# A change to a kernel

A Trainium2 kernel in raw Bass. Each change is traced through the code before it is run; then its result is given, and at the end why.

## The inputs

From the reference program:

~~~python
D_MODEL = 2048
BATCH = 1
SEQ = 256
DEPTH = 1
PLE_DIM = 256
ATTN_HEADS = 8
ATTN_HEAD_DIM = 128
ATTN_WIDTH = ATTN_HEADS * ATTN_HEAD_DIM
MOBA_BLOCK = 256
MOBA_TOPK = 3
MOBA_Q_BLOCK = 128
REL_BUCKETS = 32
REL_MAX_DISTANCE = 128
SSM_D_INNER = D_MODEL
SSM_HEAD_DIM = 64
SSM_HEADS = SSM_D_INNER // SSM_HEAD_DIM
SSM_GROUPS = 4
SSM_STATE = 128
SSM_CONV = 4
SSM_CHUNK = 256
SSM_CONV_DIM = SSM_D_INNER + 2 * SSM_GROUPS * SSM_STATE
SC_WIDTH = D_MODEL // 2
SC_CONV = 3
N_BRANCHES = 3
D_FF = 4 * D_MODEL
IN_PROJ_WIDTH = 3 * ATTN_WIDTH + SSM_D_INNER + SSM_CONV_DIM + SSM_HEADS + 3 * SC_WIDTH + N_BRANCHES * D_MODEL
NORM_EPS = 1e-6
NEG_INF = -1e30
kernel_name = "hybrid_moba_ssd_shortconv_trunk"
_drawn_inputs = setup_inputs
def setup_inputs(seed: int = 0) -> dict:
    key = jax.random.key(seed)
    ks = jax.random.split(key, 32)
    def w(k, fan_in, fan_out):
        return jax.random.normal(k, (DEPTH, fan_in, fan_out), jnp.float32) * fan_in ** -0.5
    def gain(k, width):
        return 1.0 + 0.05 * jax.random.normal(k, (DEPTH, width), jnp.float32)
    u = jax.random.uniform(ks[8], (DEPTH, SSM_HEADS), jnp.float32)
    dt0 = jnp.exp(u * (math.log(0.1) - math.log(0.001)) + math.log(0.001))
    return {
        "x": jax.random.normal(ks[0], (BATCH, SEQ, D_MODEL), jnp.float32),
        "p": jax.random.normal(ks[1], (DEPTH, BATCH, SEQ, PLE_DIM), jnp.float32),
        "rel_bias": 0.5 * jax.random.normal(ks[2], (REL_BUCKETS, ATTN_HEADS), jnp.float32),
        "g_mix_pre": gain(ks[3], D_MODEL),
        "w_in": w(ks[4], D_MODEL, IN_PROJ_WIDTH),
        "ssm_conv_w": jax.random.normal(ks[5], (DEPTH, SSM_CONV, SSM_CONV_DIM), jnp.float32) * SSM_CONV ** -0.5,
        "ssm_conv_b": 0.01 * jax.random.normal(ks[6], (DEPTH, SSM_CONV_DIM), jnp.float32),
        "ssm_dt_bias": dt0 + jnp.log(-jnp.expm1(-dt0)),
        "ssm_a_log": jnp.log(jax.random.uniform(ks[9], (DEPTH, SSM_HEADS), jnp.float32, 1.0, 16.0)),
        "ssm_d": 1.0 + 0.1 * jax.random.normal(ks[10], (DEPTH, SSM_HEADS), jnp.float32),
        "ssm_norm_g": gain(ks[11], SSM_D_INNER),
        "sc_conv_w": jax.random.normal(ks[12], (DEPTH, SC_CONV, SC_WIDTH), jnp.float32) * SC_CONV ** -0.5,
        "w_br_attn": w(ks[13], ATTN_WIDTH, D_MODEL),
        "w_br_ssm": w(ks[14], SSM_D_INNER, D_MODEL),
        "w_br_conv": w(ks[15], SC_WIDTH, D_MODEL),
        "w_out": w(ks[16], D_MODEL, D_MODEL),
        "g_mix_post": gain(ks[17], D_MODEL),
        "g_mlp_pre": gain(ks[18], D_MODEL),
        "w_mlp_up": w(ks[19], D_MODEL, D_FF),
        "w_mlp_down": w(ks[20], D_FF, D_MODEL),
        "g_mlp_post": gain(ks[21], D_MODEL),
        "g_ple_pre": gain(ks[22], D_MODEL),
        "w_ple_gate": w(ks[23], D_MODEL, D_MODEL),
        "w_ple_proj": w(ks[24], PLE_DIM, D_MODEL),
        "g_ple_post": gain(ks[25], D_MODEL),
    }
def setup_inputs(seed=0):
    import zlib
    import numpy as np
    out = dict(_drawn_inputs(seed))
    spreads = {}
    factors = {'ssm_conv_b': 8.0, 'g_ple_pre': 5.77}
    for name, (base, spread) in spreads.items():
        noise = np.random.default_rng([zlib.crc32(name.encode()), seed]).standard_normal(out[name].shape)
        drawn = base * np.exp(spread * noise) if base else spread * noise
        out[name] = __import__('jax').numpy.asarray(drawn.astype(out[name].dtype))
    for name, factor in factors.items():
        out[name] = (out[name] * factor).astype(out[name].dtype)
    return out
~~~

## The kernel

This version passes the check below. Parts that the changes do not touch are left out, as marked.

~~~python
from contextlib import ExitStack
import numpy as np
import concourse.bass as bass
from concourse import mybir
F32 = mybir.dt.float32
F32R = mybir.dt.float32r
ALU = mybir.AluOpType
ACT = mybir.ActivationFunctionType
AX = mybir.AxisListType
ds = bass.ds
P = 128
T = 256
D = 2048
DT = D // P
HEADS, BUCKETS = 8, 32
GROUPS, GROUP_HEADS, HEAD_DIM = 4, 8, 64
SSM_HEADS = GROUPS * GROUP_HEADS
EPS = 1e-6
MASKED = -1e30
CAUSAL = T + P
SLOTS = 4
LEAD = SLOTS - 1
BLOCK = 4
STAGES = [
# ... lines 25 to 27 left out
    ("ga", 48, 16),
    ("gc", 48, 16),
# ... lines 30 to 42 stand in the diff
_u = _b = 0
for _name, _units, _blocks in STAGES:
    UNIT0[_name], BLOCK0[_name] = _u, _b
# ... lines 46 to 53 left out
def bucket_starts():
    n = np.arange(T)
    nf = np.maximum(n, 1).astype(np.float32)
    half = BUCKETS // 2
# ... lines 58 to 61 left out
def build(nc, wstream, x_in, p_in, consts_in, heads_in, rel_in, out):
# ... lines 63 to 65 left out
    def place(name, shape, dt=F32, where=None):
        size = 4 * int(np.prod(shape[1:]))
        if where is None:
            where = at[0]
            at[0] += (size + 31) // 32 * 32
        return nc.alloc_sbuf_tensor_at(name, shape, dt, offset=where)
    def region(kib):
        where = at[0]
# ... lines 74 to 78 left out
    xT = place("x_T", [P, DT, T])
    act1 = place("act1", [P, DT, 2, T], F32R)
# ... lines 81 to 89 left out
    ones = place("ones", [P, P])
    pT = place("p_T", [P, 2, T])
    p_act = place("p_act", [P, 2, 2, T], F32R)
    dt_raw = place("dt_raw", [SSM_HEADS, T])
    head_consts = place("head_consts", [SSM_HEADS, 2])
    w1 = region(16)
    merged = place("merged", [P, DT, T], where=w1)
# ... lines 97 to 100 left out
    v_h = place("v_h", [P, T], where=w1 + 12288)
    v_tok = place("v_tok", [P, 2, P], where=w1 + 13312)
# ... lines 103 to 108 stand in the diff
    w3 = region(48)
    y_att = place("y_att", [P, 8, 2, T], F32R, where=w3)
    conv = place("conv", [P, 32, T], where=w3 + 16384)
    bc = place("bc", [P, 8, T], where=w3 + 16384)
    cb = place("cb", [P, GROUPS, CAUSAL], where=w3)
# ... lines 114 to 117 left out
    decay = place("decay", [P, 4, CAUSAL], where=t0)
    group_sq = place("group_sq", [P, 4, T], where=t0)
# ... lines 120 to 132 left out
    act3 = place("act3", [P, DT, 2, T], F32R, where=w3)
    emb = place("emb", [P, DT, T], where=w3 + 32768)
    rel = place("rel", [HEADS, BUCKETS], where=w3)
# ... lines 136 to 138 left out
    with ctx:
        def sem(name):
            return ctx.enter_context(nc.semaphore(name))
        ps = ctx.enter_context(nc.psum_tensor("ps", [P, 8, 512], F32))
        pair = [ps[:, 2 * g:2 * g + 2, :] for g in range(2)]
        bank = [ps[:, i, :] for i in range(8)]
        w_loaded = [sem(f"w_loaded{s}") for s in range(SLOTS)]
        hi_ready, lo_ready, unit_done = sem("hi_ready"), sem("lo_ready"), sem("unit_done")
        right_copied, block_done = sem("right_copied"), sem("block_done")
        x_loaded = [sem(f"x_loaded{i}") for i in range(4)]
        p_loaded, consts_loaded = sem("p_loaded"), sem("consts_loaded")
# ... lines 150 to 155 stand in the diff
        normed, normed_hi, normed_lo = sem("normed"), sem("normed_hi"), sem("normed_lo")
        o_normed = sem("o_normed")
        x_updated, x_updated_pool = sem("x_updated"), sem("x_updated_pool")
        head_staged, scores_done = sem("head_staged"), sem("scores_done")
        logits_ready, negmax_ready, exp_ready = sem("logits_ready"), sem("negmax_ready"), sem("exp_ready")
        denom_inv, probs_ready, probsT_done = sem("denom_inv"), sem("probs_ready"), sem("probsT_done")
        probsT_copied, v_tok_ready = sem("probsT_copied"), sem("v_tok_ready")
        pv_done, y_att_hi = sem("pv_done"), sem("y_att_hi")
        sc_product, sc_taps, sc_gated, sc_hi = sem("sc_product"), sem("sc_taps"), sem("sc_gated"), sem("sc_hi")
        gate_ready, branch_summed, branch_gated = sem("gate_ready"), sem("branch_summed"), sem("branch_gated")
        merged_hi = sem("merged_hi")
        dt_summed, bc_taps, bc_ready, cb_done, cb_masked = (
            sem("dt_summed"), sem("bc_taps"), sem("bc_ready"), sem("cb_done"), sem("cb_masked"))
# ... lines 169 to 175 stand in the diff
        group_var, group_std_ready, group_rs = sem("group_var"), sem("group_std_ready"), sem("group_rs")
        y_normed, y_ssm_hi, y_ssm_lo = sem("y_normed"), sem("y_ssm_hi"), sem("y_ssm_lo")
        p_hi, p_split = sem("p_hi"), sem("p_split")
        up_summed, hidden_hi, down_summed = sem("up_summed"), sem("hidden_hi"), sem("down_summed")
        merged_zero, ple_summed, ple_gate, out_stored = (
            sem("merged_zero"), sem("ple_summed"), sem("ple_gate"), sem("out_stored"))
# ... lines 182 to 184 left out
        ON_POOL = (1, 3, 5)
# ... lines 186 to 210 left out
        def _(act):
            def split_hi(e, c):
                s = c % SLOTS
                act.wait_ge(w_loaded[s], e * 4 + 16 * (c // SLOTS + 1))
                if c >= SLOTS or not isinstance(e, int):
                    act.wait_ge(unit_done, e + (c + 1 - SLOTS))
                act.activation(whi[:, s, :], raw[:, s, :], ACT.Copy).then_inc(hi_ready, 1)
            def step(e, c):
                if isinstance(e, int) and e + c + LEAD >= UNITS:
                    return
                split_hi(e, c + LEAD)
            def copy_right(ue, uc, be, bc_):
                g = bc_ % 2
                act.wait_ge(unit_done, ue + (uc + 1))
                if bc_ >= 2 or not isinstance(be, int):
                    act.wait_ge(block_done, be + (bc_ - 1))
                act.activation(right[:, g], pair[g][:, :, T:2 * T], ACT.Copy).then_inc(right_copied, 1)
# ... lines 228 to 240 stand in the diff
                act.wait_ge(var_ready, r + 1)
# ... lines 242 to 247 left out
            def first_pair(k, U, B, finish=None):
                for c in range(8):
# ... lines 250 to 252 left out
                    if c >= 6:
                        copy_right(0, U + c, 0, B + c - 6)
                        if finish:
                            finish(c - 6)
# ... lines 257 to 274 stand in the diff
                    step(it * 8, c)
                    if c % 4 == 3:
                        copy_right(it * 8, c, it * 2, c // 4)
# ... lines 278 to 318 left out
            for c in range(8):
# ... lines 320 to 323 left out
                if c == 1:
                    act.wait_ge(soft_dve, 1)
                    act.activation(s_exp[:, :], s_abs[:, :], ACT.Exp).then_inc(soft_act, 1)
                    act.activation(ah[:, :], head_consts[:, 1:2], ACT.Exp).then_inc(soft_act, 1)
# ... lines 328 to 332 left out
            def group_std(g):
                act.wait_ge(group_var, g + 1)
                act.activation(rg[:, :], rg[:, :], ACT.Sqrt).then_inc(group_std_ready, 1)
            def group_hi(g):
                act.wait_ge(y_normed, g + 1)
                act.activation(act2[:, ds(g * 4, 4), 0, :], z[:, :, :], ACT.Copy).then_inc(y_ssm_hi, 1)
# ... lines 339 to 383 stand in the diff
                        copy_right(it * 16, U + c, it * 4, B + c // 4)
# ... lines 385 to 390 stand in the diff
            def emb_unit(i):
                U, B = UNIT0[f"emb{i}"], BLOCK0[f"emb{i}"]
# ... lines 393 to 410 stand in the diff
            std(2)
            def hidden(be, b):
                act.wait_ge(block_done, be + (BLOCK0["mlp"] + b + 1))
                act.activation(act2[:, 2 * b:2 * b + 2, 0, :], ev[:, b % 2], ACT.Copy).then_inc(hidden_hi, 1)
            def quarter(e, be, first=False, last=False):
# ... lines 416 to 422 left out
                for b in range(8, 16):
# ... lines 424 to 426 left out
                    if last:
                        act.wait_ge(block_done, be + BLOCK0["mlp"] + b + 1)
                        square(1, b - 8, merged[:, 2 * (b - 8):2 * (b - 8) + 2])
            quarter(0, 0, first=True)
# ... lines 431 to 437 stand in the diff
            std(4)
            U, B = UNIT0["ple"], BLOCK0["ple"]
            def gated(b):
                act.wait_ge(ple_summed, b + 1)
                act.activation(ev[:, b % 2], ev[:, b % 2], ACT.Sigmoid).then_inc(ple_gate, 1)
                act.wait_ge(block_done, B + b + 1)
# ... lines 444 to 452 left out
        def _(dve):
            def split_lo(e, c):
                s = c % SLOTS
                dve.wait_ge(hi_ready, e + (c + 1))
                dve.tensor_tensor(wlo[:, s, :], raw[:, s, :], whi[:, s, :], ALU.subtract)\
                   .then_inc(lo_ready, 1)
            def step(e, c):
                if isinstance(e, int) and e + c + LEAD >= UNITS:
                    return
                split_lo(e, c + LEAD)
            def sum_to(dst, be, bc_, signal):
                g = bc_ % 2
                dve.wait_ge(right_copied, be + (bc_ + 1))
                dve.tensor_tensor(dst, pair[g][:, :, 0:T], right[:, g], ALU.add).then_inc(signal, 1)
# ... lines 467 to 474 stand in the diff
                   .then_inc(var_ready, 1)
# ... lines 476 to 479 left out
            def norm_x(k, gain, j):
# ... lines 481 to 488 left out
                for b in (2 * j, 2 * j + 1):
                    dve.wait_ge(normed_hi, 8 * k + b + 1)
                    dve.tensor_tensor(act1[:, 2 * b:2 * b + 2, 1, :], ev[:, b % 2],
                                      act1[:, 2 * b:2 * b + 2, 0, :], ALU.subtract).then_inc(normed_lo, 1)
            def first_pair(k, gain, U, finish):
# ... lines 494 to 499 stand in the diff
                            dve.wait_ge(normed_lo, 8 * k + 8)
                        finish(c - 6)
            def add_normed(k, gain):
                for b in range(8):
                    for t in range(2):
                        i = dve.scalar_tensor_tensor(
                            merged[:, 2 * b + t, :], merged[:, 2 * b + t, :],
                            consts[:, gain + 2 * b + t:gain + 2 * b + t + 1], rs[:, :], ALU.mult, ALU.mult)
                    i.then_inc(o_normed, 1)
                    if b not in ON_POOL:
# ... lines 510 to 522 stand in the diff
                for c in range(8):
                    step(it * 8, U + c)
# ... lines 525 to 688 left out
            def segments(g, half):
                dve.wait_ge(a_rows_loaded[half], g * 16 + 16)
                for i in range(4):
# ... lines 692 to 694 left out
                    ins = dve.tensor_scalar(decay[:, i, T:CAUSAL], a_rows[:, h, P:T],
                                            a_tok[:, 1, ds(g * 8 + h, 1)], 0.0, ALU.subtract, ALU.min)
                ins.then_inc(seg_ready, 1)
            def mix(g, half):
# ... lines 699 to 705 stand in the diff
                          g * 4 + t, k, xs_taps if t == 3 else None)
            def group_variance(g):
                dve.wait_ge(group_summed, g + 1)
                dve.tensor_scalar(rg[:, :], bank[4][:, 0:T], 1.0 / 512, EPS, ALU.mult, ALU.add)\
                   .then_inc(group_var, 1)
            def group_norm(g):
                dve.wait_ge(group_std_ready, g + 1)
                dve.reciprocal(rg[:, :], rg[:, :]).then_inc(group_rs, 1)
                dve.wait_ge(group_rs, g + 1)
                for t in range(4):
                    ins = dve.scalar_tensor_tensor(z[:, t, :], z[:, t, :], column(g * 4 + (G_SSM + t)),
                                                   rg[:, :], ALU.mult, ALU.mult)
                ins.then_inc(y_normed, 1)
            def group_lo(g):
                dve.wait_ge(y_ssm_hi, g + 1)
                dve.tensor_tensor(act2[:, ds(g * 4, 4), 1, :], z[:, :, :], act2[:, ds(g * 4, 4), 0, :],
                                  ALU.subtract).then_inc(y_ssm_lo, 1)
            def group(g, first):
# ... lines 724 to 751 stand in the diff
                                xdt[:, k, :].rearrange("p (h d) -> p h d", d=HEAD_DIM),
                                bank[4 + k].rearrange("p (h d) -> p h d", d=HEAD_DIM),
# ... lines 754 to 770 stand in the diff
                                xs[:, t, :], xs[:, t, :], column(g * 4 + (D_SKIP + t)),
                                bank[6 + t // 2][:, t % 2 * T:t % 2 * T + T], ALU.mult, ALU.add)
# ... lines 773 to 775 left out
                        dve.tensor_tensor(z[:, :, :], xs[:, :, :], z[:, :, :], ALU.mult).then_inc(y_gated, 1)
# ... lines 777 to 822 stand in the diff
                sum_to(ev[:, b % 2], be, BLOCK0["mlp"] + b, up_summed)
                dve.wait_ge(up_summed, qe + (b + 1))
                dve.scalar_tensor_tensor(ev[:, b % 2], ev[:, b % 2], 0.0, ev[:, b % 2], ALU.max, ALU.mult)\
                   .then_inc(block_done, 1)
                dve.wait_ge(hidden_hi, qe + (b + 1))
                dve.tensor_tensor(act2[:, 2 * b:2 * b + 2, 1, :], ev[:, b % 2],
                                  act2[:, 2 * b:2 * b + 2, 0, :], ALU.subtract)
# ... lines 830 to 843 stand in the diff
                    g = (BLOCK0["mlp"] + b) % 2
                    sum_to(right[:, g], be, BLOCK0["mlp"] + b, down_summed)
                    dve.wait_ge(down_summed, qe + (b - 7))
                    y = merged[:, 2 * (b - 8):2 * (b - 8) + 2]
                    dve.tensor_tensor(y, y, right[:, g], ALU.add).then_inc(block_done, 1)
            quarter(0, 0, 0, first=True)
# ... lines 850 to 858 stand in the diff
            def gated(b):
                sum_to(ev[:, b % 2], 0, B + b, ple_summed)
                dve.wait_ge(ple_gate, b + 1)
                dve.tensor_tensor(merged[:, 2 * b:2 * b + 2], ev[:, b % 2], emb[:, 2 * b:2 * b + 2], ALU.mult)\
                   .then_inc(block_done, 1)
# ... lines 864 to 872 left out
        def _(pool):
            pool.memset(ones[:, :], 1.0).then_inc(made, 1)
            pool.memset(ident[:, :], 0.0).then_inc(ident_made, 1)
# ... lines 876 to 881 stand in the diff
                    if b == 0:
                        pool.tensor_copy(sq_sum[:, :], sq[:, :]).then_inc(sq_added, 1)
                    else:
                        pool.wait_ge(sq_added, 7 * k + b)
                        pool.tensor_tensor(sq_sum[:, :], sq_sum[:, :], sq[:, :], ALU.add).then_inc(sq_added, 1)
            pool.wait_ge(rel_loaded, 16)
            pool.memset(bias_row[:, T:CAUSAL], MASKED)
            starts = bucket_starts()
            for b in range(BUCKETS):
                first, end = T - starts[b + 1], T - starts[b]
# ... lines 892 to 918 left out
            def load_rows(first, half):
# ... lines 920 to 937 stand in the diff
                s, g = c % SLOTS, bc_ % 2
                place = place or (lambda i, t: i * 256 + t * P)
                if first and (bc_ >= 2 or not isinstance(be, int)):
                    pe.wait_ge(block_done, be + (bc_ - 1))
                for i, kt in enumerate(kts):
                    for t in range(tiles):
# ... lines 944 to 948 left out
                        mm = pe.matmul(out_[:, T:2 * T], wlo[:, s, at_:at_ + P], a[:, 0, :],
                                       start=False, stop=last and i == len(kts) - 1)
                return mm
            def unit(e, c, act_of, j, be, bc_, n=BLOCK):
                pe.wait_ge(lo_ready, e + (c + 1))
                products(e, c, act_of, range(4 * j, 4 * j + 4), be, bc_, j == 0, j == n - 1)\
                    .then_inc(unit_done, 1)
            def of(tensor):
                return lambda kt: tensor[:, kt]
# ... lines 958 to 960 left out
            def sum_pooled(k):
                pe.wait_ge(sq_added, 7 * k + 7)
                sum_pair(sq_sum, True, False)
                pe.wait_ge(sq_ready, 8 * k + 8)
# ... lines 965 to 971 stand in the diff
                    j = i // 2
# ... lines 973 to 979 stand in the diff
                for c in range(8):
                    unit(it * 8, U + c, of(act1), c % 4, it * 2, B + c // 4)
            U, B = UNIT0["att"], BLOCK0["att"]
            pe.wait_ge(ident_made, 2)
            with pe.Fori(0, 8) as h:
                for c in range(8):
                    unit(h * 8, U + c, of(act1), c % 4, h * 2, B + c // 4)
                    if c == 0:
# ... lines 988 to 992 left out
                        for k in range(2):
                            mm = pe.transpose(bank[5][:, k * P:k * P + P], v_h[:, k * P:k * P + P], ident[:, :])
                        mm.then_inc(scores_done, 1)
                    if c == 3:
                        pe.wait_ge(probs_ready, h + 1)
                        for k in range(3):
                            mm = pe.transpose(bank[6][:, k * P:k * P + P], att[:, k * P:k * P + P], ident[:, :])
# ... lines 1000 to 1020 left out
            for c in range(8):
# ... lines 1022 to 1028 left out
                if c == 5:
                    pe.wait_ge(a_ready, 1)
                    pe.wait_ge(cb_masked, GROUPS)
                    for i, src in enumerate((dtv, a_cum)):
                        for k in range(2):
                            mm = pe.transpose(bank[4][:, 64 * i + 32 * k:64 * i + 32 * k + 32],
                                              src[:, k * P:k * P + P], ident[0:SSM_HEADS, 0:SSM_HEADS])
# ... lines 1036 to 1055 stand in the diff
                            pe.matmul(y, xdt[:, 0, h * HEAD_DIM:(h + 1) * HEAD_DIM], decay[:, i, 0:T],
                                      start=True, stop=False)
# ... lines 1058 to 1074 stand in the diff
            pe.wait_ge(p_split, 1)
            def emb_unit(i):
                U, B = UNIT0[f"emb{i}"], BLOCK0[f"emb{i}"]
                pe.wait_ge(lo_ready, U + 1)
                for half in range(2):
# ... lines 1080 to 1094 stand in the diff
                for i in range(n):
                    for j in range(4):
# ... lines 1097 to 1102 left out
            with pe.Fori(1, 4) as q:
                with pe.Fori(0, 4) as it:
# ... lines 1105 to 1111 stand in the diff
            with pe.Fori(1, 4) as it:
                blocks(it * 8, U, it * 2, B, act1, 2)
# ... lines 1114 to 1118 left out
def _in_turns(blocks):
    first = blocks[:2].transpose(1, 0, 2, 3)
    return np.concatenate([first.reshape(-1, P, 1024), blocks[2:].reshape(-1, P, 1024)])
def _tiles(v):
    return v.reshape(-1, P).T
def kernel(**inputs):
# ... lines 1125 to 1128 left out
    Q, K, V, Z, XBC, DTC, SB, SC, SH, G = 0, 1024, 2048, 3072, 5120, 8192, 8224, 9248, 10272, 11296
    parts = []
    def put(units):
        parts.append(units.reshape(-1, P, 1024))
# ... lines 1133 to 1139 left out
    for g0, branch in ((G, a["w_br_attn"][0]), (G + 2 * D, a["w_br_conv"][0])):
        gates, branches = _blocks(w, g0, g0 + D), _blocks(branch, 0, D)
# ... lines 1142 to 1145 left out
    gates, branches = _blocks(w, G + D, G + 2 * D), _blocks(a["w_br_ssm"][0], 0, D)
    put(xsb[0:2])
    for g in range(GROUPS):
# ... lines 1149 to 1166 stand in the diff
    consts = np.concatenate(
# ... lines 1168 to 1192 left out
~~~

## The check

Each version is built for the chip and then run in the instruction-level simulator with its race detector on. The run must end, and the outputs must be finite and agree with the reference within bounds. A version can fail by a data race, a semaphore race, a deadlock, NaN or inf, wrong values, a read of memory that it has not written, or a refusal by the build. The simulator fills memory that was never written with NaN and refuses most reads of bytes that still belong to an earlier tile. The race detector takes semaphore waits and drains, with what follows from them, as order. Queue order serves between TensorE's matmuls and transposes, except in the row-tile case below; on another engine it does not order a compute instruction's write after an earlier compute instruction's read, whatever the distance. It also counts as data races, when nothing orders them, two engines on one PSUM bank and 32-partition quadrant, reads included; two matmuls from different row tiles of one tiling mode into one bank and quadrant; and two Pool instructions in which different Q7 cores both read or both write the same 16 partitions, the cores being counted from each operand's start partition. A wait on an engine's compute instruction covers its earlier compute instructions. Most reads of SBUF or PSUM bytes last written under another tensor's name are refused, padding included.

## Change 1, to the kernel above

~~~diff
--- before.py
+++ after.py
@@ -30,13 +30,12 @@
     ("xs", 8, 2),
     ("ssd", 64, 16),
     ("gm", 56, 14),
+    ("out", 32, 8),
     ("emb0", 1, 2),
-    ("out0", 16, 4),
     ("emb1", 1, 2),
-    ("out1", 16, 4),
+    ("mlp", 256, 64),
     ("emb2", 1, 2),
     ("emb3", 1, 2),
-    ("mlp", 256, 64),
     ("ple", 32, 8),
 ]
 UNIT0, BLOCK0 = {}, {}
@@ -103,6 +102,7 @@
     negmax = place("negmax", [P, 2], where=w1 + 14336)
     denom = place("denom", [P, 2], where=w1 + 14368)
     w2 = region(32)
+    x_sq = place("x_sq", [P, 8, 2 * T], where=w2)
     qkv = place("qkv", [P, 24, T], where=w2)
     y_sc = place("y_sc", [P, 8, 2, T], F32R, where=w2)
     act2 = place("act2", [P, DT, 2, T], F32R, where=w2)
@@ -150,6 +150,7 @@
         heads_loaded, rel_loaded = sem("heads_loaded"), sem("rel_loaded")
         made, ident_made, mask_made = sem("made"), sem("ident_made"), sem("mask_made")
         bias_filled, bias_stored, bias_loaded = sem("bias_filled"), sem("bias_stored"), sem("bias_loaded")
+        x_squared, x_sq_added, x_summed = sem("x_squared"), sem("x_sq_added"), sem("x_summed")
         sq_ready, sq_added, pooled_summed = sem("sq_ready"), sem("sq_added"), sem("pooled_summed")
         piece_ready, piece_summed = sem("piece_ready"), sem("piece_summed")
         var_ready, std_ready, rs_ready = sem("var_ready"), sem("std_ready"), sem("rs_ready")
@@ -169,7 +170,8 @@
         soft_dve, soft_act = sem("soft_dve"), sem("soft_act")
         a_ready, a_stored, tok_done, tok_copied = sem("a_ready"), sem("a_stored"), sem("tok_done"), sem("tok_copied")
         a_rows_loaded = [sem("a_rows_loaded0"), sem("a_rows_loaded1")]
-        seg_ready, decay_ready, mix_ready = sem("seg_ready"), sem("decay_ready"), sem("mix_ready")
+        seg_ready, decay_ready = sem("seg_ready"), sem("decay_ready")
+        mix_ready = [sem("mix_ready0"), sem("mix_ready1")]
         xs_taps, xs_ready, xsT_done, xdt_ready = sem("xs_taps"), sem("xs_ready"), sem("xsT_done"), sem("xdt_ready")
         y_done, z_ready, y_skipped, y_gated = sem("y_done"), sem("z_ready"), sem("y_skipped"), sem("y_gated")
         group_squared, group_summed = sem("group_squared"), sem("group_summed")
@@ -228,13 +230,13 @@
             def square(k, b, src):
                 if b:
                     act.wait_ge(sq_added, 7 * k + b)
-                else:
-                    act.wait_ge(piece_summed, 8 * k + 8)
+                elif k:
+                    act.wait_ge(piece_summed, 8 * k)
                 act.activation(sq[:, :], src, ACT.Square).then_inc(sq_ready, 1)
             def square_piece(k, b):
                 if b >= 2:
-                    act.wait_ge(piece_summed, 8 * k + b - 1)
-                elif k:
+                    act.wait_ge(piece_summed, 8 * (k - 1) + b - 1)
+                else:
                     act.wait_ge(pooled_summed, k)
                 act.activation(pieces[b % 2][:, :], xT[:, 2 * b:2 * b + 2], ACT.Square).then_inc(piece_ready, 1)
             def std(r):
@@ -257,18 +259,17 @@
             def sigmoid_gate(slot, be, bc_):
                 act.wait_ge(block_done, be + (bc_ + 1))
                 act.activation(ev[:, slot], ev[:, slot], ACT.Sigmoid).then_inc(gate_ready, 1)
+            act.dma_start(rel[:, :], rel_in).then_inc(rel_loaded, 16)
             act.dma_start(consts[:, :], consts_in).then_inc(consts_loaded, 16)
-            act.dma_start(rel[:, :], rel_in).then_inc(rel_loaded, 16)
-            act.dma_start(head_consts[:, :], heads_in).then_inc(heads_loaded, 16)
-            act.dma_start(pT[:, :, :], p_in).then_inc(p_loaded, 16)
             act.wait_ge(made, 1)
             act.activation(rg[:, 0:1], ones[:, 0:1], ACT.Sqrt)
             for b in range(8):
                 act.wait_ge(x_loaded[b // 2], 16)
-                square_piece(0, b)
+                act.activation(x_sq[:, b, :], xT[:, 2 * b:2 * b + 2], ACT.Square).then_inc(x_squared, 1)
+            split_hi(0, 0)
             std(0)
-            for n in range(LEAD):
-                split_hi(0, n)
+            split_hi(0, 1)
+            split_hi(0, 2)
             first_pair(0, UNIT0["qkv"], BLOCK0["qkv"])
             with act.Fori(1, 6) as it:
                 for c in range(8):
@@ -339,45 +340,46 @@
             def group(g, first):
                 for c in range(16):
                     step(g * 16, U + c)
-                    if c == 0:
-                        if not first:
-                            group_std(g - 1)
-                    if c in (0, 10):
-                        act.wait_ge(seg_ready, g * 2 + (c // 10 + 1))
+                    if c == 1 and not first:
+                        group_std(g - 1)
+                    if c in (1, 11):
+                        act.wait_ge(seg_ready, g * 2 + (c // 11 + 1))
                         act.activation(decay[:, :, :], decay[:, :, :], ACT.Exp).then_inc(decay_ready, 1)
-                    if c == 1 and not first:
+                    if c == 3 and not first:
                         group_hi(g - 1)
                     if c % 4 == 3:
                         copy_right(g * 16, U + c, g * 4, B + c // 4)
-                    if c == 5:
+                    if c == 6:
                         act.wait_ge(xs_taps, g * 4 + 4)
                         act.activation(xs[:, :, :], xs[:, :, :], ACT.Silu).then_inc(xs_ready, 1)
                     if c == 8:
                         act.wait_ge(block_done, g * 4 + (B + 2))
                         act.activation(z[:, :, :], z[:, :, :], ACT.Silu).then_inc(z_ready, 1)
-                    if c == 14:
+                    if c == 15:
                         act.wait_ge(y_gated, g + 1)
                         act.activation(group_sq[:, :, :], z[:, :, :], ACT.Square).then_inc(group_squared, 1)
             group(0, True)
             with act.Fori(1, GROUPS) as g:
                 group(g, False)
-            group_std(GROUPS - 1)
-            group_hi(GROUPS - 1)
             U, B = UNIT0["gm"], BLOCK0["gm"]
             def split_merged(e, u, be, bc_):
                 act.wait_ge(block_done, be + (bc_ + 1))
                 act.activation(act3[:, ds(e + 2 * u, 2), 0, :], merged[:, ds(e + 2 * u, 2), :], ACT.Copy)\
                    .then_inc(merged_hi, 1)
-            def branch_pair(ue, uc, be, bc_, e):
+            def branch_pair(ue, uc, be, bc_, e, first=False):
+                ends = (6, 7) if first else (3, 7)
                 for c in range(8):
                     step(ue, uc + c)
-                    if c % 4 == 3:
-                        copy_right(ue, uc + c, be, bc_ + c // 4)
-                        split_merged(e, c // 4, be, bc_ + c // 4)
-            for slot in range(2):
-                sigmoid_gate(slot, 0, B - 2 + slot)
-            with act.Fori(0, 3) as it:
-                branch_pair(it * 16, U, it * 4, B, it * 4)
+                    if first and c == 1:
+                        group_std(GROUPS - 1)
+                    if first and c == 3:
+                        group_hi(GROUPS - 1)
+                    if c in ends:
+                        u = ends.index(c)
+                        copy_right(ue, uc + c, be, bc_ + u)
+                        split_merged(e, u, be, bc_ + u)
+            def branches_gates(it, first=False):
+                branch_pair(it * 16, U, it * 4, B, it * 4, first)
                 for c in range(8, 16):
                     step(it * 16, U + c)
                     if c % 4 == 3:
@@ -385,6 +387,11 @@
                     if c == 12:
                         sigmoid_gate(0, it * 4, B + 2)
                 sigmoid_gate(1, it * 4, B + 3)
+            for slot in range(2):
+                sigmoid_gate(slot, 0, B - 2 + slot)
+            branches_gates(0, first=True)
+            with act.Fori(1, 3) as it:
+                branches_gates(it)
             branch_pair(0, U + 48, 0, B + 12, 12)
             act.wait_ge(p_loaded, 16)
             act.activation(p_act[:, :, 0, :], pT[:, :, :], ACT.Copy).then_inc(p_hi, 1)
@@ -393,18 +400,16 @@
                 step(0, U)
                 copy_right(0, U, 0, B)
                 copy_right(0, U, 0, B + 1)
-            for half in range(2):
-                emb_unit(half)
-                U, B = UNIT0[f"out{half}"], BLOCK0[f"out{half}"]
-                for b in range(4):
-                    for c in range(4):
-                        step(0, U + 4 * b + c)
-                    copy_right(0, U + 4 * b + 3, 0, B + b)
-                    act.wait_ge(block_done, B + b + 1)
-                    square(0, 4 * half + b, merged[:, 8 * half + 2 * b:8 * half + 2 * b + 2])
-            emb_unit(2)
+            U, B = UNIT0["out"], BLOCK0["out"]
+            for b in range(8):
+                for c in range(4):
+                    step(0, U + 4 * b + c)
+                copy_right(0, U + 4 * b + 3, 0, B + b)
+                act.wait_ge(block_done, B + b + 1)
+                square(0, b, merged[:, 2 * b:2 * b + 2])
+            emb_unit(0)
             std(1)
-            emb_unit(3)
+            emb_unit(1)
             for b in range(8):
                 wait_x(act, 0, b)
                 square_piece(1, b)
@@ -431,7 +436,9 @@
             with act.Fori(1, 3) as it:
                 quarter(it * 64, it * 16)
             quarter(192, 48, last=True)
+            emb_unit(2)
             std(3)
+            emb_unit(3)
             for b in range(8):
                 wait_x(act, 1, b)
                 square_piece(2, b)
@@ -467,8 +474,10 @@
             def column(i):
                 return consts[:, ds(i, 1)]
             def variance(r):
-                if r % 2 == 0:
-                    dve.wait_ge(piece_summed, 4 * r + 8)
+                if r == 0:
+                    dve.wait_ge(x_summed, 1)
+                elif r % 2 == 0:
+                    dve.wait_ge(piece_summed, 4 * r)
                 else:
                     dve.wait_ge(pooled_summed, r // 2 + 1)
                 dve.tensor_scalar(rs[:, :], bank[4][:, 0:T], 1.0 / D, EPS, ALU.mult, ALU.add)\
@@ -494,6 +503,9 @@
                 for c in range(8):
                     if c < 4:
                         norm_x(k, gain, c)
+                    if k == 0 and c == 0:
+                        split_lo(0, 1)
+                        split_lo(0, 2)
                     step(0, U + c)
                     if c >= 6:
                         if c == 6:
@@ -510,13 +522,21 @@
                         dve.wait_ge(o_normed, 8 * k + b + 1)
                         dve.tensor_tensor(xT[:, 2 * b:2 * b + 2], xT[:, 2 * b:2 * b + 2],
                                           merged[:, 2 * b:2 * b + 2], ALU.add).then_inc(x_updated, 1)
+            dve.wait_ge(x_squared, 2)
+            dve.tensor_tensor(x_sq[:, 0, :], x_sq[:, 0, :], x_sq[:, 1, :], ALU.add).then_inc(x_sq_added, 1)
+            for b in range(2, 8):
+                dve.wait_ge(x_squared, b + 1)
+                dve.wait_ge(x_sq_added, b - 1)
+                dve.tensor_tensor(x_sq[:, 0, :], x_sq[:, 0, :], x_sq[:, b, :], ALU.add).then_inc(x_sq_added, 1)
+            dve.wait_ge(x_sq_added, 7)
+            dve.tensor_tensor(x_sq[:, 0, 0:T], x_sq[:, 0, 0:T], x_sq[:, 0, T:2 * T], ALU.add)\
+               .then_inc(x_sq_added, 1)
             for i in range(4):
                 dve.wait_ge(x_loaded[i], 16)
             dve.wait_ge(consts_loaded, 16)
+            split_lo(0, 0)
             variance(0)
             inverse(0)
-            for n in range(LEAD):
-                split_lo(0, n)
             U, B = UNIT0["qkv"], BLOCK0["qkv"]
             first_pair(0, G_MIX_PRE, U, lambda b: sum_to(qkv[:, 2 * b:2 * b + 2], 0, B + b, block_done))
             with dve.Fori(1, 6) as it:
@@ -699,7 +719,7 @@
                 dve.wait_ge(decay_ready, g * 2 + (half + 1))
                 dve.tensor_tensor(decay[:, :, :], decay[:, :, :],
                                   cb[:, ds(g, 1), :].to_broadcast([P, 4, CAUSAL]), ALU.mult)\
-                   .then_inc(mix_ready, 1)
+                   .then_inc(mix_ready[half], 1)
             def taps(g, k):
                 for t in range(4):
                     conv4(lambda a, b: ev[:, t // 2, t % 2, a:b], lambda a, b: xs[:, t, a:b],
@@ -724,28 +744,34 @@
                 for c in range(16):
                     step(g * 16, U + c)
                     if c == 0:
+                        dve.wait_ge(block_done, g * 4 + B)
+                        dve.wait_ge(lo_ready, g * 16 + (U + 1 + LEAD))
+                        taps(g, 3)
+                        dve.wait_ge(xs_taps, g * 4 + 1)
+                        taps(g, 2)
+                    if c == 1:
                         if not first:
                             group_variance(g - 1)
                         segments(g, 0)
-                    if c == 1:
-                        if not first:
-                            group_norm(g - 1)
-                        dve.wait_ge(block_done, g * 4 + B)
-                        dve.wait_ge(lo_ready, g * 16 + (U + 1 + LEAD))
-                        taps(g, 3)
-                    if c == 2:
-                        if not first:
+                    if c == 2 and not first:
+                        group_norm(g - 1)
+                    if c == 3:
+                        if first:
+                            dve.wait_ge(lo_ready, U + c + 1 + LEAD)
+                        else:
                             group_lo(g - 1)
-                        dve.wait_ge(xs_taps, g * 4 + 1)
-                        taps(g, 2)
-                    if c == 3:
+                            dve.wait_ge(y_ssm_lo, g)
+                        sum_to(z[:, 0:2, :], g * 4, B, block_done)
+                    if c == 4:
                         dve.wait_ge(xs_taps, g * 4 + 2)
                         taps(g, 1)
-                        mix(g, 0)
-                    if c == 4:
+                    if c == 5:
                         dve.wait_ge(xs_taps, g * 4 + 3)
                         taps(g, 0)
                     if c == 7:
+                        dve.wait_ge(lo_ready, g * 16 + (U + c + 1 + LEAD))
+                        sum_to(z[:, 2:4, :], g * 4, B + 1, block_done)
+                    if c == 8:
                         dve.wait_ge(xsT_done, g + 1)
                         for k in range(2):
                             ins = dve.tensor_tensor(
@@ -754,17 +780,14 @@
                                 dt_tok[:, k, ds(g * 8, 8)].unsqueeze(2).to_broadcast([P, 8, HEAD_DIM]),
                                 ALU.mult)
                         ins.then_inc(xdt_ready, 1)
-                    if c in (3, 7):
-                        dve.wait_ge(lo_ready, g * 16 + (U + c + 1 + LEAD))
-                        sum_to(z[:, 2 * (c // 4):2 * (c // 4) + 2, :], g * 4, B + c // 4, block_done)
                     if c in (11, 15):
                         sum_to(ev[:, c // 4 - 2], g * 4, B + c // 4, block_done)
-                    if c == 9:
+                    if c == 10:
                         dve.wait_ge(y_done, g * 2 + 1)
                         segments(g, 1)
-                    if c == 11:
+                    if c == 12:
                         mix(g, 1)
-                    if c == 13:
+                    if c == 14:
                         dve.wait_ge(y_done, g * 2 + 2)
                         for t in range(4):
                             ins = dve.scalar_tensor_tensor(
@@ -777,46 +800,50 @@
             group(0, True)
             with dve.Fori(1, GROUPS) as g:
                 group(g, False)
-            group_variance(GROUPS - 1)
-            group_norm(GROUPS - 1)
-            group_lo(GROUPS - 1)
             U, B = UNIT0["gm"], BLOCK0["gm"]
-            def branch_pair(ue, uc, be, bc_, e, merge):
+            def branch_pair(ue, uc, be, bc_, e, merge, first=False):
+                ends = (6, 7) if first else (3, 7)
                 for c in range(8):
                     step(ue, uc + c)
-                    if c % 4 == 3:
-                        u = c // 4
+                    if first and c == 1:
+                        group_variance(GROUPS - 1)
+                    if first and c == 2:
+                        group_norm(GROUPS - 1)
+                    if first and c == 3:
+                        group_lo(GROUPS - 1)
+                    if c in ends:
+                        u = ends.index(c)
                         gate_branch(be, bc_ + u, u, merge + (u + 1), e + 2 * u, first=False)
                         dve.wait_ge(merged_hi, merge + (u + 1 - 16))
                         dve.tensor_tensor(act3[:, ds(e + 2 * u, 2), 1, :], merged[:, ds(e + 2 * u, 2), :],
                                           act3[:, ds(e + 2 * u, 2), 0, :], ALU.subtract)
-            with dve.Fori(0, 3) as it:
-                branch_pair(it * 16, U, it * 4, B, it * 4, it * 2 + 16)
+            def branches_gates(it, first=False):
+                branch_pair(it * 16, U, it * 4, B, it * 4, it * 2 + 16, first)
                 for c in range(8, 16):
                     step(it * 16, U + c)
                     if c % 4 == 3:
                         sum_to(ev[:, c // 4 - 2], it * 4, B + c // 4, block_done)
+            branches_gates(0, first=True)
+            with dve.Fori(1, 3) as it:
+                branches_gates(it)
             branch_pair(0, U + 48, 0, B + 12, 12, 22)
             dve.wait_ge(p_hi, 1)
             dve.tensor_tensor(p_act[:, :, 1, :], pT[:, :, :], p_act[:, :, 0, :], ALU.subtract).then_inc(p_split, 1)
             def emb_sums(i):
                 for t in range(2):
                     sum_to(emb[:, 4 * i + 2 * t:4 * i + 2 * t + 2], 0, BLOCK0[f"emb{i}"] + t, block_done)
-            for half in range(2):
-                step(0, UNIT0[f"emb{half}"])
-                emb_sums(half)
-                U, B = UNIT0[f"out{half}"], BLOCK0[f"out{half}"]
-                for b in range(4):
-                    for c in range(4):
-                        step(0, U + 4 * b + c)
-                    sum_to(merged[:, 8 * half + 2 * b:8 * half + 2 * b + 2], 0, B + b, block_done)
-            step(0, UNIT0["emb2"])
-            emb_sums(2)
+            U, B = UNIT0["out"], BLOCK0["out"]
+            for b in range(8):
+                for c in range(4):
+                    step(0, U + 4 * b + c)
+                sum_to(merged[:, 2 * b:2 * b + 2], 0, B + b, block_done)
+            step(0, UNIT0["emb0"])
+            emb_sums(0)
+            step(0, UNIT0["emb1"])
             variance(1)
-            step(0, UNIT0["emb3"])
             inverse(1)
             add_normed(0, G_MIX_POST)
-            emb_sums(3)
+            emb_sums(1)
             variance(2)
             inverse(2)
             def hidden(be, qe, b):
@@ -830,14 +857,12 @@
             def quarter(e, be, qe, first=False):
                 if first:
                     first_pair(1, G_MLP_PRE, UNIT0["mlp"], lambda b: hidden(0, 0, b))
-                    for t in range(DT):
-                        i = dve.memset(merged[:, t, :], 0.0)
-                    i.then_inc(merged_zero, 1)
-                    dve.wait_ge(merged_zero, 1)
                 for b in range(2 * first, 8):
                     for c in range(4):
                         step(e, UNIT0["mlp"] + 4 * b + c)
                     hidden(be, qe, b)
+                if first:
+                    dve.wait_ge(merged_zero, 1)
                 for b in range(8, 16):
                     for c in range(4):
                         step(e, UNIT0["mlp"] + 4 * b + c)
@@ -850,9 +875,13 @@
             with dve.Fori(1, 3) as it:
                 quarter(it * 64, it * 16, it * 8)
             quarter(192, 48, 24)
+            step(0, UNIT0["emb2"])
+            emb_sums(2)
+            step(0, UNIT0["emb3"])
             variance(3)
             inverse(3)
             add_normed(1, G_MLP_POST)
+            emb_sums(3)
             variance(4)
             inverse(4)
             U, B = UNIT0["ple"], BLOCK0["ple"]
@@ -876,6 +905,8 @@
             pool.wait_ge(ident_made, 1)
             pool.affine_select(out=ident[:, :], in_=ident[:, :], compare_op=ALU.not_equal, fill=1.0, base=0,
                                pattern=[[-1, P]], channel_multiplier=1).then_inc(ident_made, 1)
+            pool.dma_start(head_consts[:, :], heads_in).then_inc(heads_loaded, 16)
+            pool.dma_start(pT[:, :, :], p_in).then_inc(p_loaded, 16)
             def add_squares(k):
                 for b in range(7):
                     pool.wait_ge(sq_ready, 8 * k + b + 1)
@@ -920,18 +951,31 @@
                 pool.dma_start(a_rows[:, 4 * half:4 * half + 4, :],
                                rows[ds(first + 4 * half, 4), :].partition_broadcast(P))\
                     .then_inc(a_rows_loaded[half], 16)
+            def mix_first(g):
+                pool.wait_ge(decay_ready, g * 2 + 1)
+                pool.tensor_tensor(decay[:, :, :], decay[:, :, :],
+                                   cb[:, ds(g, 1), :].to_broadcast([P, 4, CAUSAL]), ALU.mult)\
+                    .then_inc(mix_ready[0], 1)
             load_rows(0, 0)
             load_rows(0, 1)
+            pool.wait_ge(cb_masked, GROUPS)
             with pool.Fori(0, GROUPS - 1) as g:
                 for half in range(2):
+                    if half == 0:
+                        mix_first(g)
                     pool.wait_ge(seg_ready, g * 2 + (half + 1))
                     load_rows(g * 8 + 8, half)
+            mix_first(GROUPS - 1)
             for k in range(3):
                 add_squares(k)
                 for b in ON_POOL:
                     pool.wait_ge(o_normed, 8 * k + b + 1)
                     pool.tensor_tensor(xT[:, 2 * b:2 * b + 2], xT[:, 2 * b:2 * b + 2],
                                        merged[:, 2 * b:2 * b + 2], ALU.add).then_inc(x_updated_pool, 1)
+                if k == 0:
+                    pool.wait_ge(x_updated, 8 - len(ON_POOL))
+                    pool.wait_ge(x_updated_pool, len(ON_POOL))
+                    pool.memset(merged[:, :, :], 0.0).then_inc(merged_zero, 1)
         @block.tensor
         def _(pe):
             def products(e, c, act_of, kts, be, bc_, first, last, tiles=2, place=None):
@@ -965,7 +1009,7 @@
                 sum_pair(sq, False, True).then_inc(pooled_summed, 1)
             def sum_pieces(k):
                 for b in range(8):
-                    pe.wait_ge(piece_ready, 8 * k + b + 1)
+                    pe.wait_ge(piece_ready, 8 * (k - 1) + b + 1)
                     sum_pair(pieces[b % 2], b == 0, b == 7).then_inc(piece_summed, 1)
             def first_pair(c, k, bc_):
                 for i in range(8):
@@ -973,7 +1017,8 @@
                     pe.wait_ge(normed_lo, 8 * k + 2 * j + 2)
                     unit(0, c + i, of(act1), j, 0, bc_ + i % 2)
             pe.wait_ge(made, 1)
-            sum_pieces(0)
+            pe.wait_ge(x_sq_added, 8)
+            pe.matmul(bank[4][:, 0:T], ones[:, :], x_sq[:, 0, 0:T], start=True, stop=True).then_inc(x_summed, 1)
             U, B = UNIT0["qkv"], BLOCK0["qkv"]
             first_pair(U, 0, B)
             with pe.Fori(1, 6) as it:
@@ -1036,20 +1081,27 @@
                     mm.then_inc(tok_done, 1)
             U, B = UNIT0["ssd"], BLOCK0["ssd"]
             pe.wait_ge(tok_copied, 1)
-            with pe.Fori(0, GROUPS) as g:
+            def sum_group(g):
+                pe.wait_ge(group_squared, g + 1)
+                for t in range(4):
+                    mm = pe.matmul(bank[4][:, 0:T], ones[:, :], group_sq[:, t, :], start=t == 0, stop=t == 3)
+                mm.then_inc(group_summed, 1)
+            def group(g, first):
                 for c in range(16):
                     unit(g * 16, U + c, of(act1), c % 4, g * 4, B + c // 4)
-                    if c == 6:
+                    if c == 0 and not first:
+                        sum_group(g - 1)
+                    if c == 7:
                         pe.wait_ge(xs_ready, g + 1)
                         for k in range(2):
                             for t in range(4):
                                 mm = pe.transpose(bank[4 + k][:, t * P:t * P + P], xs[:, t, k * P:k * P + P],
                                                   ident[:, :])
                         mm.then_inc(xsT_done, 1)
-                    if c in (8, 12):
-                        half = c // 12
+                    if c in (9, 13):
+                        half = c // 13
                         pe.wait_ge(xdt_ready, g + 1)
-                        pe.wait_ge(mix_ready, g * 2 + (half + 1))
+                        pe.wait_ge(mix_ready[half], g + 1)
                         for i in range(4):
                             h = 4 * half + i
                             y = bank[6 + half][HEAD_DIM * (i % 2):HEAD_DIM * (i % 2 + 1), i // 2 * T:i // 2 * T + T]
@@ -1058,17 +1110,20 @@
                             mm = pe.matmul(y[:, P:T], xdt[:, 1, h * HEAD_DIM:(h + 1) * HEAD_DIM],
                                            decay[:, i, T:CAUSAL], start=False, stop=True)
                         mm.then_inc(y_done, 1)
-                    if c == 15:
-                        pe.wait_ge(group_squared, g + 1)
-                        for t in range(4):
-                            mm = pe.matmul(bank[4][:, 0:T], ones[:, :], group_sq[:, t, :],
-                                           start=t == 0, stop=t == 3)
-                        mm.then_inc(group_summed, 1)
+            group(0, True)
+            with pe.Fori(1, GROUPS) as g:
+                group(g, False)
             U, B = UNIT0["gm"], BLOCK0["gm"]
-            with pe.Fori(0, 3) as it:
+            for c in range(8):
+                if c == 6:
+                    pe.wait_ge(y_ssm_lo, GROUPS)
+                unit(0, U + c, of(act2), c // 2, 0, B + c % 2)
+                if c == 0:
+                    sum_group(GROUPS - 1)
+            for c in range(8, 16):
+                unit(0, U + c, of(act1), c % 4, 0, B + c // 4)
+            with pe.Fori(1, 3) as it:
                 for c in range(16):
-                    if c == 3:
-                        pe.wait_ge(y_ssm_lo, GROUPS)
                     unit(it * 16, U + c, of(act2 if c < 8 else act1), c % 4, it * 4, B + c // 4)
             for c in range(8):
                 unit(0, U + 48 + c, of(act2), c % 4, 0, B + 12 + c // 4)
@@ -1080,15 +1135,13 @@
                     mm = products(0, U, of(p_act), range(2), 0, B + half, True, True,
                                   place=lambda i, t: half * 512 + i * 256 + t * P)
                 mm.then_inc(unit_done, 1)
-            for half in range(2):
-                emb_unit(half)
-                U, B = UNIT0[f"out{half}"], BLOCK0[f"out{half}"]
-                with pe.Fori(0, 2) as it:
-                    for c in range(8):
-                        unit(it * 8, U + c, of(act3), c % 4, it * 2, B + c // 4)
-            emb_unit(2)
+            U, B = UNIT0["out"], BLOCK0["out"]
+            with pe.Fori(0, 4) as it:
+                for c in range(8):
+                    unit(it * 8, U + c, of(act3), c % 4, it * 2, B + c // 4)
+            emb_unit(0)
             sum_pooled(0)
-            emb_unit(3)
+            emb_unit(1)
             sum_pieces(1)
             U, B = UNIT0["mlp"], BLOCK0["mlp"]
             def blocks(e, c, be, bc_, src, n):
@@ -1105,7 +1158,9 @@
                     blocks(q * 64 + it * 8, U, q * 16 + it * 2, B, act1, 2)
                 with pe.Fori(0, 4) as it:
                     blocks(q * 64 + it * 8, U + 32, q * 16 + it * 2, B + 8, act2, 2)
+            emb_unit(2)
             sum_pooled(1)
+            emb_unit(3)
             sum_pieces(2)
             U, B = UNIT0["ple"], BLOCK0["ple"]
             first_pair(U, 2, B)
@@ -1149,18 +1204,19 @@
         put(zb[2 * g:2 * g + 2])
         put(xsb[2 * g + 2:2 * g + 4] if g < 3 else gates[0:2])
     for i in range(4):
-        put(branches[2 * i:2 * i + 2])
+        put(branches[2 * i:2 * i + 2] if i else _in_turns(branches[:2]))
         if i < 3:
             put(gates[2 * i + 2:2 * i + 4])
     emb = a["w_ple_proj"][0].reshape(2, P, 4, 2, 256).transpose(2, 1, 3, 0, 4)
     outs = _blocks(a["w_out"][0], 0, D)
-    for part in (emb[0], outs[:4], emb[1], outs[4:], emb[2:]):
-        put(part)
+    put(outs)
+    put(emb[:2])
     up, down = a["w_mlp_up"][0], a["w_mlp_down"][0]
     for q in range(4):
         ups = _blocks(up, D * q, D * (q + 1))
         put(ups if q else _in_turns(ups))
         put(_blocks(down[D * q:D * (q + 1)], 0, D))
+    put(emb[2:])
     put(_in_turns(_blocks(a["w_ple_gate"][0], 0, D)))
     wstream = np.concatenate(parts)
     assert wstream.shape == (UNITS, P, 1024)
~~~

### Trace

1. The hunks, in order.
 - STAGES: a single "out" (32 units, 8 blocks) before emb0; emb0/emb1 come before mlp, emb2/emb3 after it.
 - `x_sq` at w2 (8×512×4 = 16 KiB); new semaphores x_squared, x_sq_added, x_summed; mix_ready becomes two semaphores.
 - ACT: square/square_piece counts shift by one round; DMA queues change; first squares go to x_sq; prologue splits move around std(0).
 - ACT ssd group: trips shift; the last group_std/group_hi move into gm; the first gm pair ends at c = 6, 7; out/emb/std reordered.
 - DVE: the same shifts, a tree over x_sq, splits 1 and 2 inside first_pair, emb steps moved, the merged memset removed.
 - Pool: two DMAs, mix_first, a merged memset.
 - PE: x_sq sum, sum_group one unit later, in-turn gm, out/emb reorder.
 - Host: weight order to match.

2. First norm. The DVE waits `x_squared, 2`, adds, increments x_sq_added to 1. For b = 2 it waits x_squared 3 and x_sq_added 1; b = 7 waits 8 and 6 and leaves 7. The fold waits 7 and leaves 8; PE waits 8, multiplies into bank 4 columns 0:256, sets x_summed; variance(0) waits 1. Could qkv, on the same bytes, be written too soon? The DVE writes qkv only after variance(0), so after the PE read. Closed by `dve.wait_ge(x_summed, 1)`.

3. Renumbered pieces. sum_pieces now runs for k = 1, 2. `piece_ready, 8 * (k - 1) + b + 1` gives 1..8, then 9..16. square(1, 0) waits piece_summed 8 and square(2, 0) waits 16; variance(2) and variance(4) wait 8 and 16. square_piece(1, 0) waits pooled_summed 1, which sum_pooled(0) supplies. The counts agree.

4. Prologue splits. ACT issues split_hi(0,0), std(0), split_hi 1 and 2. The DVE issues split_lo(0,0), variance(0), inverse(0), then norm_x and split_lo 1 and 2. variance(0) needs only hi_ready 1 ahead of it, and that increment stands before std(0) on ACT. No cycle here.

5. mix_first. Pool waits decay_ready 2g+1, multiplies decay by cb (both SBUF, legal for Pool), increments mix_ready[0]. PE at c = 9 waits mix_ready[0] ≥ g+1; segments(g,1) at c = 10 waits y_done 2g+1, so decay is rewritten after Pool's write and PE's read. For half 1 the DVE feeds mix_ready[1]. cb is covered by `pool.wait_ge(cb_masked, GROUPS)`. load_rows for half 0 follows seg_ready 2g+1, so the DVE has read the old rows.

6. Earlier taps. At c = 0 the DVE rewrites xs, which its own `xs*z` read at c = 14 of the previous group. Is the write ordered after the read? `dve.wait_ge(block_done, g * 4 + B)` is met by the c = 15 sum_to, which is later on the DVE than that read, and a wait covers earlier instructions of the engine. PE's reads of xs precede xsT_done, which the DVE waited on. z at c = 3 waits y_ssm_lo g after group_lo, so group_lo's reads of z are covered; ACT's group_hi read is covered by y_ssm_hi inside group_lo.

7. sum_group moved to c = 0 of the next group. It writes bank 4 after xdt_ready was waited on in the previous group; group_variance reads bank 4 at c = 1; the next transposes there wait xs_ready, which follows taps(g,0) on the DVE, after that read. segments(g,0) overwrites group_sq bytes after group_summed. Ordered.

8. First gm pair. Units c = 0..7 use j = c//2 and block c%2, matching `_in_turns(branches[:2])`; the empty tail reshapes to zero rows. Units 0..5 read act2 of groups 0..2: lo_ready for gm's first unit comes from DVE trip c = 13 of group 3, after group_lo(2). Units 6 and 7 read group 3 and wait y_ssm_lo 4. Block B finishes at c = 6, where copy_right waits U+7. That holds.

9. merged memset on Pool waits x_updated 5 and x_updated_pool 3, so both engines' reads are over; the DVE waits merged_zero before its first accumulation into merged.

10. The out/emb tail. Let E0 = UNIT0["emb0"] and E1 = E0 + 1 = UNIT0["emb1"]. ACT runs `emb_unit(0)`, `std(1)`, `emb_unit(1)`. DVE runs `step(0, UNIT0["emb0"])`, `emb_sums(0)`, `step(0, UNIT0["emb1"])`, `variance(1)`.
 ACT's emb_unit(0) step issues split_hi(E0+3), bringing hi_ready to E0+4. It then copies right twice and enters std(1), which has `act.wait_ge(var_ready, r + 1)`, so var_ready ≥ 2.

11. Can the DVE reach variance(1)? Its step for E1 is split_lo(0, E1+3), whose line is `dve.wait_ge(hi_ready, e + (c + 1))`: hi_ready ≥ E1+4 = E0+5. The available count is E0+4. The missing increment is split_hi(E1+3), issued only by ACT's emb_unit(1), after std(1). The early return at UNITS does not apply, since mlp and ple follow.
 ACT thus waits for var_ready 2 from the DVE, and the DVE waits for hi_ready E0+5 from ACT.

12. Could anything else break this cycle? hi_ready is incremented only in split_hi in the printed lines, and PE and Pool feed neither semaphore. In the old order variance(1) stood before `step(0, UNIT0["emb3"])`, while ACT had std(1) between emb_unit(2) and emb_unit(3), so var_ready came first. The new order swaps exactly that pair. PE afterwards also stops: sum_pieces(1) waits on ACT's later square_piece.

13. The later tail repeats the shape: `step(0, UNIT0["emb3"])` before variance(3), while ACT has std(3) before emb_unit(3). It would hang too, but is not reached.

14. Weighing. The new accesses in steps 2 to 9 are closed by the quoted waits, and no earlier race or wrong value appears in the printed lines. The cycle of step 11 depends on counts alone, so it holds on every schedule. The forecast is a hang at the end of the out stage, with ACT in std(1) and the DVE in the split of unit E1+3.

Verdict before the run: it deadlocks (chance of passing: 3 in 100).

### Result

The version deadlocked.

~~~text
DeadlockException: Deadlock detected!
simulate(): machine quiescent with 56 timeline(s) still parked — deadlock:
  core 0 I-1350: parked on SemWait { wait: SyncWait { sync_type: semaphore, id: 131, ant_name: Some("var_ready"), wait_mode: sem_ge_imm, wait_value: Some(2), wait_reg: None }, receive_overhead_ns: 8 }
  core 0 I-4360: parked on SemWait { wait: SyncWait { sync_type: semaphore, id: 104, ant_name: Some("hi_ready"), wait_mode: sem_ge_imm, wait_value: Some(375), wait_reg: None }, receive_overhead_ns: 7 }
  core 0 I-5610: parked on SemWait { wait: SyncWait { sync_type: semaphore, id: 137, ant_name: Some("o_normed"), wait_mode: sem_ge_imm, wait_value: Some(2), wait_reg: None }, receive_overhead_ns: 35 }
[cut]
~~~

## Trying a fix

Steps 10 and 11 found it: ACT parks on `var_ready` 2 in `std(1)`, the DVE on `hi_ready` 375, their E0+5; Pool's `o_normed` 2 follows, the rest being cut. Moving each `variance` before its `step` supplies `var_ready` first; step 13's pair needs the same.

~~~diff
--- before.py
+++ after.py
@@ -840,6 +840,6 @@
             step(0, UNIT0["emb0"])
             emb_sums(0)
+            variance(1)
             step(0, UNIT0["emb1"])
-            variance(1)
             inverse(1)
             add_normed(0, G_MIX_POST)
@@ -878,6 +878,6 @@
             step(0, UNIT0["emb2"])
             emb_sums(2)
+            variance(3)
             step(0, UNIT0["emb3"])
-            variance(3)
             inverse(3)
             add_normed(1, G_MLP_POST)
~~~

`variance(1)` needs only `pooled_summed` 1, which PE gives after `emb_unit(0)`; `std(1)` then returns, ACT issues the missing split, and the DVE reaches `inverse(1)`. The second copies of `emb1` and `emb3` need block counts that `emb_sums(0)` and `emb_sums(2)` already gave. No total or count changes. The remaining risk is a fault in the unreached MLP and PLE stages or a race that the hang hid; both look closed in the printed lines. Chance of passing: 87 in 100.

The patched version passed the check.

The pass confirms the first moved pair, without which the run had hung, and shows no fault behind it. The second pair was not run alone, and the patched version was not run on a chip. The patch cures the fault and keeps the change; it gives up only the order that put the DVE's steps of `emb1` and `emb3`, each of which splits the unit three ahead, before the variances, and that order cannot run to the end while ACT has `std(1)` and `std(3)` before `emb_unit(1)` and `emb_unit(3)`.

## Why change 1 failed

The rule comes from the code: each engine runs its own stream in order, so a signal must not stand behind a wait that only the engine waiting for that signal can satisfy later.

Before the change, `variance(1)` stood ahead of `step(0, UNIT0["emb3"])`, matching ACT's `std(1)` between its two emb units.

A chip would likely hang too (not run): the Trainium skill's page on debugging hangs names an unsatisfiable set of semaphore waits as a cause.

The trace in hindsight. Steps 10 and 11 decided it, and their counts hold against the printed lines. Step 1 calls the sum over `x_sq` a tree: the adds form a chain into slot 0 with one fold at the end, as step 2 counts them. Step 13's second cycle was not reached in the failing run; the patched version moves `variance(3)` as well, so no run showed that cycle by itself. Step 12 rightly limits its claim on `hi_ready` to the printed lines; parts of ACT's code are left out.

To carry over. When a step that waits or signals is moved around a handshake between two engines, compare both engines' orders: a signal the first engine waits for must not be issued behind a wait on something that engine issues only afterwards.
